# A change to a kernel

A Trainium2 kernel in raw Bass. Each change is traced through the code before it is run; then its result is given, and at the end why.

## The inputs

From the reference program:

~~~python
D_MODEL = 1024
BATCH = 1
SEQ = 512
DEPTH = 4
CHUNK = 64
N_MIXERS = 3
CONV_A_WIDTH = 31
CONV_C_WIDTH = 3
SGU_BLOCK = 128
SGU_HEADS = 8
SGU_WIDTH = 2 * D_MODEL
SGU_GROUP = SGU_WIDTH // SGU_HEADS
D_FF = -(-8 * D_MODEL // (3 * 256)) * 256
D_PLE = 256
ALPHA = (2 * DEPTH) ** 0.25
BETA = (8 * DEPTH) ** -0.25
LN_EPS = 1e-5
N_A = (DEPTH + 2) // 3
N_B = (DEPTH + 1) // 3
N_C = DEPTH // 3
kernel_name = "interleaved_conv_sgu_shortconv_deepnorm_trunk"
_drawn_inputs = setup_inputs
def setup_inputs(seed: int = 0) -> dict:
    key = jax.random.key(seed)
    ks = jax.random.split(key, 32)
    f32 = jnp.float32
    def nrm(k, shape, scale):
        return jax.random.normal(k, shape, f32) * scale
    D, E = D_MODEL, SGU_WIDTH
    return {
        "x": nrm(ks[0], (BATCH, SEQ, D), 1.0),
        "p": nrm(ks[1], (DEPTH, BATCH, SEQ, D_PLE), 1.0),
        "a_w_pw1": nrm(ks[2], (N_A, D, 2 * D), D ** -0.5),
        "a_b_pw1": nrm(ks[3], (N_A, 2 * D), 0.02),
        "a_w_dw": nrm(ks[4], (N_A, CONV_A_WIDTH, D), CONV_A_WIDTH ** -0.5),
        "a_b_dw": nrm(ks[5], (N_A, D), 0.02),
        "a_ln_g": 1.0 + nrm(ks[6], (N_A, D), 0.02),
        "a_ln_b": nrm(ks[7], (N_A, D), 0.02),
        "a_w_pw2": nrm(ks[8], (N_A, D, D), BETA * D ** -0.5),
        "b_w_in": nrm(ks[9], (N_B, D, 2 * E), D ** -0.5),
        "b_b_in": nrm(ks[10], (N_B, 2 * E), 0.02),
        "b_ln_g": 1.0 + nrm(ks[11], (N_B, E), 0.02),
        "b_ln_b": nrm(ks[12], (N_B, E), 0.02),
        "b_w_s": nrm(ks[13], (N_B, SGU_HEADS, SGU_BLOCK, SGU_BLOCK), SGU_BLOCK ** -0.5),
        "b_b_s": 1.0 + nrm(ks[14], (N_B, SGU_HEADS, SGU_BLOCK), 0.02),
        "b_w_out": nrm(ks[15], (N_B, E, D), BETA * E ** -0.5),
        "c_w_in": nrm(ks[16], (N_C, D, 3 * D), D ** -0.5),
        "c_w_conv": nrm(ks[17], (N_C, CONV_C_WIDTH, D), CONV_C_WIDTH ** -0.5),
        "c_w_out": nrm(ks[18], (N_C, D, D), BETA * D ** -0.5),
        "ln1_g": 1.0 + nrm(ks[19], (DEPTH, D), 0.02),
        "ln1_b": nrm(ks[20], (DEPTH, D), 0.02),
        "ln2_g": 1.0 + nrm(ks[21], (DEPTH, D), 0.02),
        "ln2_b": nrm(ks[22], (DEPTH, D), 0.02),
        "ffn_w_gate": nrm(ks[23], (DEPTH, D, D_FF), D ** -0.5),
        "ffn_w_up": nrm(ks[24], (DEPTH, D, D_FF), D ** -0.5),
        "ffn_w_down": nrm(ks[25], (DEPTH, D_FF, D), BETA * D_FF ** -0.5),
        "ple_w_gate": nrm(ks[26], (DEPTH, D, D), D ** -0.5),
        "ple_w_proj": nrm(ks[27], (DEPTH, D_PLE, D), D_PLE ** -0.5),
        "ple_norm_g": 1.0 + nrm(ks[28], (DEPTH, D), 0.02),
    }
def setup_inputs(seed=0):
    import zlib
    import numpy as np
    out = dict(_drawn_inputs(seed))
    spreads = {}
    factors = {'a_b_pw1': 8.0,
     'a_b_dw': 8.0,
     'a_ln_g': 54.896,
     'a_ln_b': 55.532,
     'b_b_in': 8.0,
     'b_ln_g': 64.0,
     'b_ln_b': 64.0,
     'b_b_s': 64.0,
     'ple_norm_g': 3.228,
     'ln1_g': 3.374,
     'ln1_b': 3.429,
     'ln2_g': 3.327,
     'ln2_b': 3.459}
    for name, (base, spread) in spreads.items():
        noise = np.random.default_rng([zlib.crc32(name.encode()), seed]).standard_normal(out[name].shape)
        drawn = base * np.exp(spread * noise) if base else spread * noise
        out[name] = __import__('jax').numpy.asarray(drawn.astype(out[name].dtype))
    for name, factor in factors.items():
        out[name] = (out[name] * factor).astype(out[name].dtype)
    return out
~~~

## The kernel

This version passes the check below. Parts that the changes do not touch are left out, as marked.

~~~python
from contextlib import ExitStack
import concourse.bass as bass
from concourse import mybir
ALU = mybir.AluOpType
ACT = mybir.ActivationFunctionType
F32 = mybir.dt.float32
F32R = mybir.dt.float32r
P = 128
BANK = 512
D_MODEL = 1024
SEQ = 512
DEPTH = 4
CHUNK = 64
X_PIECES = ((0, 1), (1, 1), (2, 2), (4, 2), (6, 2))
TAPS_A = 31
TAPS_C = 3
PHASES = 4
ROWS = P // PHASES
# ... lines 19 to 32 stand in the diff
D_FF = 2816
D_PLE = 256
ALPHA = (2 * DEPTH) ** 0.25
EPS = 1e-5
DT = D_MODEL // P
FT = D_FF // P
ET = SGU_WIDTH // P
TT = SEQ // P
PAD = TAPS_A - 1
UK = 2
RING = 6
TILES = 4
# ... lines 45 to 50 left out
PAIR_UNITS = 2
SPLIT_AT = 2 * PLAIN
WORK = 3
class Group:
    def __init__(self, stage, index, g, unit, units, mark):
        self.stage, self.index, self.g, self.unit, self.units, self.mark = stage, index, g, unit, units, mark
# ... lines 57 to 61 left out
    def end(self):
        return self.mark + self.units - 1 + TILES
class Stage:
    def __init__(self, kind, layer, k_tiles):
        self.kind, self.layer, self.k_tiles = kind, layer, k_tiles
        self.groups = []
        self.src0 = self.gate0 = self.prod0 = self.norm = self.apply = self.out0 = None
def plan():
    stages, freed = [], {}
    at = {"unit": 0, "g": 0, "mark": 0, "x": DT, "gate": 0, "prod": 0, "halves": 0, "apply": 0, "whole": 0, "pair": 0}
    def stage(kind, layer, k_tiles, n_groups, source=DT, skip=None, first=0):
# ... lines 73 to 75 left out
        s.gate0, s.prod0 = at["gate"], at["prod"]
# ... lines 77 to 114 left out
    def write(s, tiles=DT):
        s.out0 = at["x"]
        at["x"] += tiles
    for layer in range(DEPTH):
        width = DT
# ... lines 120 to 127 stand in the diff
            table_g = at["g"]
            freed[table_g] = ("rowsum_saved", 1)
# ... lines 130 to 161 left out
def trunk(nc, ins, out):
    stages, totals, freed = plan()
# ... lines 164 to 167 left out
    with ctx:
        base = [nc.sbuf_base]
# ... lines 170 to 173 left out
        def also(name, words, dt, at):
            return nc.alloc_sbuf_tensor_at(name, [P, words], dt, offset=at)
        raw, raw_at = sb("raw", RING * UK * BANK)
        w_lo = also("w_lo", RING * UK * BANK, F32R, raw_at)
        w_hi, hi_at = sb("w_hi", RING * UK * BANK, F32R)
        w_hi_f32 = also("w_hi_f32", RING * UK * BANK, F32, hi_at)
        xf, _ = sb("xf", DT * SEQ)
        a_hi, a_at = sb("a_hi", DT * SEQ, F32R)
# ... lines 182 to 188 stand in the diff
        tmp, tmp_at = sb("tmp", 6 * SEQ)
        sums_lo = also("sums_lo", 2 * SEQ, F32R, tmp_at + 4 * 4 * SEQ)
        mean, mean_at = sb("mean", SEQ)
        var, _ = sb("var", SEQ)
        mean_var = also("mean_var", 2 * SEQ, F32R, mean_at)
        pair_sums = also("pair_sums", 2 * SEQ, F32, mean_at)
        rstd, rstd_at = sb("rstd", SEQ)
        ysum = also("ysum", SEQ, F32R, rstd_at)
# ... lines 197 to 207 left out
        def tiles(t, m, n=1, width=SEQ):
            return t[:, m * width:(m + n) * width]
        def tile3(t, m, n, width=SEQ):
            return tiles(t, m, n, width).rearrange("p (n s) -> p n s", n=n)
        def many(ap, n):
            return ap.rearrange("p (o w) -> p o w", o=1).broadcast_to([P, n, ap.shape[1]])
        def bank(g, j, n=1):
            b = (g % 2) * TILES + j
            return psum[:, b * BANK:(b + n) * BANK]
# ... lines 217 to 225 left out
            return bank(g, 0, TILES).rearrange("p (h q n s) -> p h q n s", h=2, q=2, n=2)[:, :, q]
        def by_tiles(grp):
# ... lines 228 to 234 stand in the diff
        def by_halves(t, m):
            return tiles(t, m, 2).rearrange("p (n h s) -> p h n s", n=2, h=2)
        def gate_lo(m):
            return (h_hi, DT + m) if m < 6 else (h_lo, DT + m - 6)
# ... lines 239 to 245 left out
        def col(name, vec, m=0):
            c = ROW0[name] + vec * DT + m
            return prm[:, c:c + 1]
        HL = FT
        CONV_AT = 8 * SEQ
        CW = PAD + SEQ + 2
        conv_x = h_f32[:, CONV_AT:CONV_AT + DT * CW].rearrange("p (m s) -> p m s", m=DT)
        CONV_Y = HL + 8
        PROJ, PROJ_SQ = DT, 0
        V_BIAS, ROW_SUM, B_S, W_T, W_S = HL + 10, HL + 14, HL + 16, HL + 18, HL + 20
        def u_tile(f):
            return (8 + f, h_hi, 8 + f) if f < FT - 8 else (HL + 8 + f - (FT - 8), h_lo, 8 + f - (FT - 8))
        p_raw = tile3(a_f32, 2, 2).rearrange("p n s -> p (n s)")
        pt_hi, pt_lo = tiles(a_hi, 4, 2), tiles(a_hi, 6, 2)
# ... lines 260 to 294 stand in the diff
            h, n_v = SEGMENTS[i][1], SEQ // PHASES
            return (0, n_v) if h is None else (h * n_v // 2, n_v // 2)
        def segment_bank(s, i, r):
            return bank(s.taps_g + i % 2, r)[:, 0:segment_span(i)[1]]
        def moves(s, i, groups):
            n, (v0, n_v) = SEGMENTS[i][0], segment_span(i)
            y = by_phase(tiles(h_f32, CONV_Y + QUADS[n]))
            return [(rows(y, r)[:, PHASES - 1 - j, v0:v0 + n_v], rows(segment_bank(s, i, r), j))
                    for r in groups for j in range(PHASES)]
        HIGH, LOW = (2, 3), (0, 1)
        def moved(s, i):
# ... lines 306 to 319 stand in the diff
            hi, lo = (tiles(h_hi, at + 2 * c, 2) for at in (SUM_HI, SUM_LO))
            return hi, lo
        def sum_f32(c):
            return tiles(h_f32, SUM_LO + 2 * c, 2).rearrange("p (n s) -> p n s", n=TILES)
# ... lines 324 to 375 left out
        def hi_freed(u):
            for s in stages:
                if s.kind == "ffn_pairs" and 0 <= u - s.groups[-1].unit - PAIR_UNITS < RING:
                    end = s.groups[-1].unit + PAIR_UNITS
# ... lines 380 to 383 left out
        def sem(name):
            return ctx.enter_context(nc.semaphore(name))
# ... lines 386 to 388 left out
        pe_done = sem("pe_done")
# ... lines 390 to 392 left out
        prod_ready = sem("prod_ready")
# ... lines 394 to 399 left out
        pair_out = sem("pair_out")
# ... lines 401 to 409 left out
        z_ready = sem("z_ready")
        sq_ready = sem("sq_ready")
# ... lines 412 to 427 left out
        half_std = sem("half_std")
        half_norm = sem("half_norm")
# ... lines 430 to 447 stand in the diff
        rms_done = sem("rms_done")
        rms_var = sem("rms_var")
# ... lines 450 to 464 left out
        rowsum_saved = sem("rowsum_saved")
        mix_done = sem("mix_done")
        uf_ready = sem("uf_ready")
# ... lines 468 to 473 left out
        const_ready = sem("const_ready")
# ... lines 475 to 481 left out
        out_landed = sem("out_landed")
        dve_step = sem("dve_step")
# ... lines 484 to 490 stand in the diff
                self.eng, self.s, self.n = eng, s, 0
            def add(self, ins_):
                ins_.then_inc(self.s, 1)
                self.n += 1
            def settle(self, back=0):
                if self.n > back:
                    self.eng.wait_ge(self.s, self.n - back)
# ... lines 498 to 521 left out
        def _(sp):
# ... lines 523 to 528 left out
            def parts_of(s, grp, k0):
                rows, whole = slice(k0, k0 + UK), slice(None)
# ... lines 531 to 553 left out
            def load_rows():
                n_dma = 0
                for name, n in ROW_LIST:
                    ap = ins[name]
                    ap = ap.rearrange("a b n -> (a b n)") if len(ap.shape) == 3 else ap.rearrange("a n -> (a n)")
                    rows = ap.rearrange("(r c) -> r c", c=P)
                    r, end = ROW0[name], ROW0[name] + n * DT
# ... lines 561 to 616 left out
        def _(pe):
# ... lines 618 to 634 left out
            def take_half(g):
                if g >= 2:
                    name, count = freed[g - 2]
# ... lines 638 to 645 left out
            def unit_by_k(s, grp, ku, waits, last=None, between=None):
                slot, by_token = (grp.unit + ku) % RING, s.kind == "sgu_v"
# ... lines 648 to 678 left out
            def unit_by_tile(s, grp, ku, waits):
                slot, by_token = (grp.unit + ku) % RING, s.kind == "sgu_v"
# ... lines 681 to 704 left out
            def centre(s):
                pe.wait_ge(moved_high, moved(s, CENTRE_IN - 1))
                pe.wait_ge(moved_low, moved(s, CENTRE_IN - 1))
                pe.wait_ge(ysum_ready, s.layer // 3 + 1)
                for h in range(2):
# ... lines 710 to 716 stand in the diff
                pe.wait_ge(conv_sums, 4 * (s.layer // 3) + 2 * h + 2)
                pe.matmul(hcol(half_bank(s, h, 1), h), ones[:, :], hcol(tiles(tmp, 4), h), start=True, stop=True)\
# ... lines 719 to 731 stand in the diff
                pe.wait_ge(pe_done, s.groups[-1].end())
                for i, (n, h) in enumerate(SEGMENTS):
                    if i < 2:
                        take_half(s.taps_g + i)
                    else:
                        pe.wait_ge(moved_high, moved(s, i - 2))
# ... lines 738 to 755 stand in the diff
                pe.wait_ge(y_ready, 2 * s.norm + h + 1)
# ... lines 757 to 760 left out
            def stats_half(s, h):
                sum_z, sum_sq = hcol(half_bank(s, h, 0), 0), hcol(half_bank(s, h, 1), 0)
# ... lines 763 to 776 left out
                pe.matmul(sum_sq, ones[:, :], hcol(tiles(tmp, 4), h), start=True, stop=True).then_inc(half_stats, 1)
# ... lines 778 to 788 left out
            def half_by_k(s, grp, ku, h, normed=None, between=None):
                slot = (grp.unit + ku) % RING
# ... lines 791 to 805 left out
            def half_by_tile(s, grp, ku, h, signal, normed=None):
                slot = (grp.unit + ku) % RING
# ... lines 808 to 936 left out
            def embed(s):
                name, count = freed[s.groups[0].g - 1]
# ... lines 939 to 1016 left out
        def _(act):
# ... lines 1018 to 1032 left out
            def pair_hi(u):
# ... lines 1034 to 1039 left out
                act.copy(s_hi, sums).then_inc(hi_ready, 1)
                split_end[0] = u + 1
            def split_to(end):
                for u in range(split_end[0], min(end, totals["unit"])):
                    split(u)
                split_end[0] = max(end, split_end[0])
            act.copy(ones_r[:, :], ones[:, :]).then_inc(prm_ready, 1)
            act.wait_ge(first_landed, 32)
            act.copy(hi_u[0][:, 0:BANK], raw_u[0][:, 0:BANK]).then_inc(first_hi, 1)
            for m in range(DT):
                if m == 1:
                    act.wait_ge(raw_landed[0], 32)
                    act.copy(hi_u[0][:, BANK:2 * BANK], raw_u[0][:, BANK:2 * BANK]).then_inc(hi_ready, 1)
# ... lines 1053 to 1056 left out
                act.copy(tiles(h_hi, m), tiles(xf, m)).then_inc(x_hi_ready, 1)
            split_to(RING)
            act.wait_ge(prm_t_done, ROW_TILES)
            act.copy(prm[:, 0:N_ROWS], psum[:, TILES * BANK:TILES * BANK + N_ROWS]).then_inc(prm_ready, 1)
            act.wait_ge(prm_ready, 2)
            def load_silu():
                own.settle()
                own.add(act.activation(small[:, 121:122], ones[:, 0:1], ACT.Silu))
# ... lines 1065 to 1101 stand in the diff
                    .then_inc(centre_saved, 1)
            def conv_squares(s):
                z0 = Z_READY * (s.layer // 3)
                act.wait_ge(z_ready, z0 + 3)
                act.activation(tiles(tmp, 0, TILES), tiles(h_f32, CONV_Y, TILES), ACT.Square).then_inc(sq_ready, 1)
            def conv_square(s, m):
                act.wait_ge(z_ready, Z_READY * (s.layer // 3) + m)
                act.activation(square(m), tiles(h_f32, CONV_Y + m), ACT.Square).then_inc(sq_ready, 1)
            def conv_half_square(s, i):
                m, h = QUADS[SEGMENTS[i][0]], SEGMENTS[i][1]
                act.wait_ge(z_ready, Z_READY * (s.layer // 3) + i + 2)
                act.activation(hcol(square(m), h), hcol(tiles(h_f32, CONV_Y + m), h), ACT.Square).then_inc(sq_ready, 1)
            def embed(s, k):
                act.wait_ge(pt_done, 2 * s.layer + k + 1)
                act.copy(tiles(pt_hi, k), bank(s.groups[0].g + 1, k)).then_inc(pt_hi_ready, 1)
# ... lines 1117 to 1156 left out
            def last_group(s):
# ... lines 1158 to 1172 left out
                half_root(s, 1)
                split_more()
# ... lines 1175 to 1193 stand in the diff
                half_root(s, 1)
                for q in range(TILES):
                    half_affine_pair(s, 1, q)
            def hi_of(ready, count, out, tile):
                act.wait_ge(ready, count)
                act.copy(out, tile).then_inc(x_hi_ready, 1)
# ... lines 1200 to 1205 left out
            def plain_hi(s, grp):
                act.wait_ge(prod_ready, s.prod0 + grp.index + 1)
                act.copy(tiles(h_hi, 2 * grp.index, 2), tiles(h_f32, HL + 2 * grp.index, 2)).then_inc(prod_hi, 1)
            def pairs_first(s, p):
                act.wait_ge(pe_done, s.groups[p].end())
                if PAIRS * s.layer + p >= 2:
                    act.wait_ge(pair_prod, PAIRS * s.layer + p - 1)
                act.copy(piece(pair_work(p), 1), piece(bank(s.groups[p].g, 0), 0)).then_inc(pair_first, 1)
            def pairs_gate(s, p):
                act.wait_ge(pair_out, PAIRS * s.layer + p + 1)
                gate = tiles(pair_work(p), 1)
                act.activation(gate, gate, ACT.Silu, scale=-1.0).then_inc(pair_gate, 1)
# ... lines 1218 to 1243 left out
            def hidden_split(s, ku):
                act.wait_ge(pe_done, s.groups[0].mark)
                act.wait_ge(pair_prod, PAIRS * s.layer + 2 * (ku - PLAIN) + 2)
                act.copy(tiles(h_hi, 2 * ku, 2), tiles(h_f32, HL + 2 * ku, 2)).then_inc(hidden_hi, 1)
            def epilogue(s, grp):
                g = grp.g
                if s.kind == "conv_in":
                    for i in range(2):
                        act.wait_ge(pe_done, grp.tile(2 + i))
# ... lines 1253 to 1267 stand in the diff
                        save_centre(s)
                        move(s, CENTRE_IN)
# ... lines 1270 to 1275 stand in the diff
                    act.copy(tiles(tmp, 2 * (g % 2), 2), bank(g, 0, 2)).then_inc(gate_ready, 1)
                if s.kind == "short_gate":
                    act.wait_ge(prod_ready, s.prod0 + grp.index + 1)
                    for m in range(TILES * grp.index, TILES * (grp.index + 1)):
                        act.copy(tiles(a_hi, m), tiles(h_f32, CONV_Y + m)).then_inc(x_hi_ready, 1)
                if s.kind == "sgu_u":
                    for j in range(TILES):
                        f = TILES * grp.index + j
                        act.wait_ge(pe_done, grp.tile(j))
                        ins_ = act.activation(tiles(h_f32, u_tile(f)[0]), bank(g, j), ACT.Gelu_apprx_tanh,
                                              bias=col("b_b_in", f // DT, f % DT))
                        own.add(ins_) if j < TILES - 1 else ins_.then_inc(gelu_u, 1)
# ... lines 1288 to 1365 left out
            for s in stages:
# ... lines 1367 to 1376 left out
                    ffn_in(s) if s.kind == "ffn_in" else ffn_pairs(s)
                    continue
# ... lines 1379 to 1389 stand in the diff
            act.copy(out_sb(*OUT_PARTS[1]), out_psum(*OUT_PARTS[1])).then_inc(out_copied, 1)
            act.wait_ge(out_t_done, 3)
            act.copy(out_sb(*OUT_PARTS[2])[:, 0:2], out_psum(*OUT_PARTS[2], 0, 2)).then_inc(out_last, 1)
        @block.vector
        def _(dve):
            own = Steps(dve, dve_step)
            def lo_of(ready, count, out_lo, x, out_hi):
                dve.wait_ge(ready, count)
                dve.tensor_tensor(out_lo, x, out_hi.bitcast(F32), ALU.subtract).then_inc(x_ready, 1)
# ... lines 1399 to 1453 left out
            def pair_product(s, p):
# ... lines 1455 to 1457 left out
                dve.tensor_tensor(tiles(h_f32, HL + SPLIT_AT + p), tiles(work, 0), tiles(work, 1), ALU.mult).then_inc(pair_prod, 1)
            def first_weight_lo(a, ready, done):
                dve.wait_ge(ready, 1)
                part = slice(a * BANK, (a + 1) * BANK)
                dve.tensor_tensor(lo_u[0][:, part], raw_u[0][:, part], hi_u[0][:, part].bitcast(F32), ALU.subtract)\
                   .then_inc(done, 1)
            for m in range(0, DT, UK):
# ... lines 1465 to 1471 left out
                for i in range(m, m + UK):
# ... lines 1473 to 1475 left out
                    lo_of(x_hi_ready, i + 1, tiles(h_lo, i), tiles(xf, i), tiles(h_hi, i))
            lo_to(RING)
# ... lines 1478 to 1488 stand in the diff
            def conv_bias(s, m):
# ... lines 1490 to 1498 stand in the diff
                for m in range(2):
                    own.add(dve.scalar_tensor_tensor(tiles(tmp, 4 + m), conv_tile(2 + m), conv_bias(s, 2 + m), conv_tile(m),
# ... lines 1501 to 1516 stand in the diff
                dve.scalar_tensor_tensor(y, y, conv_bias(s, m), part(mean[:, :]), ALU.add, ALU.subtract).then_inc(z_ready, 1)
            def conv_sums_of(s):
# ... lines 1519 to 1524 stand in the diff
                place_centred(s, 2)
                place_centred(s, 3)
                wait_moved(s, 2)
                place_centred(s, 4)
                dve.wait_ge(z_ready, z0 + 3)
# ... lines 1530 to 1536 stand in the diff
                own.add(dve.tensor_tensor(sum_z, sum_z, conv_tile(4), ALU.add))
                own.settle(back=1)
                own.add(dve.tensor_tensor(sum_sq, tiles(tmp, 0), tiles(tmp, 1), ALU.add))
# ... lines 1540 to 1592 stand in the diff
                half_scale(s, 1, 0)
                for q in range(1, TILES):
# ... lines 1595 to 1604 stand in the diff
                        dve.wait_ge(enter_done, TILES * (s.layer // 3) + 2 * q + 2)
# ... lines 1606 to 1608 left out
                    own.add(dve.scalar_tensor_tensor(z, z, ALPHA, pair_bank(grp.g, q, h), ALU.mult, ALU.add))
# ... lines 1610 to 1651 left out
            def half_sums_of(s, h):
# ... lines 1653 to 1655 left out
                for j in range(TILES if h == 0 else 0):
                    dve.wait_ge(z_pair, 4 * n + 2 * h + j // 2 + 1)
                    own.settle()
                    ins_ = dve.tensor_tensor(t5, t5, hcol(tiles(xf, TILES + j), h), ALU.add)
# ... lines 1660 to 1831 left out
            def gated_input(s, grp):
                gate = tiles(tmp, 2 * (grp.g % 2), 2)
                dve.wait_ge(gate_ready, s.gate0 + grp.index + 1)
                for i in range(2):
                    m = 2 * grp.index + i
                    ins_ = dve.scalar_tensor_tensor(conv_x[:, m, PAD:PAD + SEQ], bank(grp.g, i),
# ... lines 1838 to 1841 left out
            def sum_tokens(s, c):
                x = lambda part, h: tile3h(xf, TILES * part, TILES, h)
                out = sum_f32(c)
                if c == 0:
                    ins_ = dve.tensor_tensor(out, x(0, 0), x(0, 1), ALU.subtract)
                elif c == 1:
                    ins_ = dve.tensor_tensor(out, x(1, 1), x(0, 1), ALU.subtract)
                else:
                    dve.wait_ge(token_sums, TILES * s.layer + c)
                    ins_ = dve.scalar_tensor_tensor(out, sum_f32(c - 1), -1.0, x(c - 2, 0), ALU.mult, ALU.subtract)
# ... lines 1852 to 1904 left out
            def epilogue(s, grp):
# ... lines 1906 to 1910 left out
                if s.kind == "short_in":
                    m0 = 2 * grp.index
                    dve.wait_ge(gate_ready, s.gate0 + grp.index + 1)
                    dve.wait_ge(pe_done, grp.end())
                    dve.tensor_tensor(conv_x[:, m0:m0 + 2, PAD:PAD + SEQ], banks3(g, 2, 2),
                                      three(tiles(tmp, 2 * (g % 2), 2), 2), ALU.mult).then_inc(prod_ready, 1)
                    dve.wait_ge(prod_ready, s.prod0 + grp.index + 1)
                    own.settle()
                    convolve(s, m0, "c_w_conv", 0, 0, TAPS_C, TAPS_C, None)
# ... lines 1920 to 1931 stand in the diff
                        gated_input(s, s.groups[2])
# ... lines 1933 to 1952 stand in the diff
                        conv_sums_of(s)
                        conv_norm(s)
                if s.kind == "short_gate":
                    own.settle()
                    y4 = tiles(h_f32, CONV_Y + TILES * grp.index, 4)
                    dve.wait_ge(pe_done, grp.end())
                    dve.tensor_tensor(y4, y4, bank(g, 0, 4), ALU.mult).then_inc(prod_ready, 1)
                    for m in range(TILES * grp.index, TILES * (grp.index + 1)):
                        lo_of(x_hi_ready, s.out0 + m + 1, tiles(a_lo, m), tiles(h_f32, CONV_Y + m), tiles(a_hi, m))
                if s.kind == "sgu_v":
                    q = grp.index
                    vq = v[:, :, q * BANK:(q + 1) * BANK]
                    if q == 0:
                        dve.wait_ge(sgu_landed, 48)
                        dve.wait_ge(rowsum_done, 1)
                        dve.tensor_scalar(tiles(h_f32, ROW_SUM, 2), bank(s.table_g, 2, 2), float(D_MODEL), None,
                                          ALU.mult).then_inc(rowsum_saved, 1)
                        dve.wait_ge(rowsum_saved, 1)
                    dve.wait_ge(pe_done, grp.end())
# ... lines 1972 to 2087 left out
~~~

## The check

Each version is built for the chip and then run in the instruction-level simulator with its race detector on. The run must end, and the outputs must be finite and agree with the reference within bounds. A version can fail by a data race, a semaphore race, a deadlock, NaN or inf, wrong values, a read of memory that it has not written, or a refusal by the build. The simulator fills memory that was never written with NaN and refuses most reads of bytes that still belong to an earlier tile.

## Change 1, to the kernel above

~~~diff
--- before.py
+++ after.py
@@ -19,14 +19,15 @@
 STEPS = TAPS_A + PHASES - 1
 BLOCKS = TAPS_A + 2 * (PHASES - 1)
 QUADS = (2, 3, 4, 5, 6, 7)
-ACT_BLOCKS = 2
-A_BLOCKS = 3
-SEGMENTS = ((0, None), (1, None), (2, None), (3, None), (4, 0), (5, 0), (4, 1), (5, 1))
-WHOLE = 4
+A_BLOCKS = 4
+SEGMENTS = ((0, None), (1, None), (2, None), (3, None), (4, None), (5, 0), (5, 1))
+WHOLE = 5
+VECTOR_MOVES = 2
 CENTRE_IN, CENTRE_AT = 3, 20
-STATS_AT = 18
-Z_READY = 9
-DIAGS_A_UNIT = 6
+STATS_AT = 22
+LAST = len(SEGMENTS) - 1
+Z_READY = 3 + len(SEGMENTS) - 2
+SQ_READY = len(SEGMENTS) - 1
 SGU_BLOCK = 128
 SGU_HEADS = 8
 SGU_WIDTH = 2 * D_MODEL
@@ -120,8 +121,8 @@
         if layer % 3 == 0:
             s = stage("conv_in", layer, DT, 4)
             s.taps_g = at["g"]
-            freed[s.taps_g] = ("z_ready", Z_READY * (layer // 3) + Z_READY - 1)
-            freed[s.taps_g + 1] = ("z_ready", Z_READY * (layer // 3) + Z_READY)
+            for i in (LAST - 1, LAST):
+                freed[s.taps_g + i % 2] = ("moved_low", len(SEGMENTS) * (layer // 3) + i + 1)
             at["g"] += 2
             apply(s)
         elif layer % 3 == 1:
@@ -182,7 +183,6 @@
         a_lo, _ = sb("a_lo", DT * SEQ, F32R)
         rep, _ = sb("rep", ROWS)
         a_f32 = also("a_f32", 2 * DT * SEQ, F32, a_at)
-        a_blocks = also("a_blocks", 2 * DT * SEQ, F32R, a_at)
         h_hi, h_at = sb("h_hi", FT * SEQ, F32R)
         h_lo, _ = sb("h_lo", FT * SEQ, F32R)
         h_f32 = also("h_f32", 2 * FT * SEQ, F32, h_at)
@@ -228,7 +228,7 @@
             return grp.stage.kind in ("ffn_in", "ple_gate") and grp.index == 1
         def half_bank(s, h, i):
             if s.kind == "conv_in":
-                return bank(s.taps_g + h, 2 + i)
+                return bank(s.taps_g + (LAST + 1 + h) % 2, 2 + i)
             return bank(s.groups[-1].tail_g + 1, 2 * h + i)
         def centre_bank(s, h):
             return bank(s.groups[-1].g + 1, 2 * h if s.kind == "mixer_out" and s.layer % 3 == 0 else h)
@@ -260,35 +260,14 @@
         x_in = a_f32[:, 0:TT * D_MODEL]
         v = a_f32[:, 0:TT * SGU_WIDTH].rearrange("p (t e) -> p t e", t=TT)
         SPLIT_LOW = CONV_AT + DT * CW
-        SPLIT_HIGH = (CONV_Y + DT) * SEQ
-        N_LOW = (HL * SEQ - SPLIT_LOW) // CW
-        N_SPLIT = 2 * len(QUADS) - 3
         BLOCK_WORDS = BLOCKS * ROWS
-        H_BLOCKS = (len(QUADS) - A_BLOCKS) * BLOCK_WORDS
-        TAPS_AT = SPLIT_HIGH + (N_SPLIT - N_LOW) * CW - HL * SEQ
-        assert TAPS_AT + 2 * TAPS_A * DT <= HL * SEQ and CW <= 2 * SEQ and CW % PHASES == 0
-        assert 2 * A_BLOCKS * BLOCK_WORDS <= 2 * DT * SEQ and H_BLOCKS + CW <= CONV_AT
-        def conv_split(n, part):
-            slot = 2 * n + part - 1
-            if slot < 0:
-                return mean_var[:, 0:CW]
-            if slot < N_LOW:
-                at = SPLIT_LOW + slot * CW
-                return h_hi[:, at:at + CW]
-            if slot < N_SPLIT:
-                at = SPLIT_HIGH - HL * SEQ + (slot - N_LOW) * CW
-                return h_lo[:, at:at + CW]
-            return (h_hi, h_lo)[part][:, H_BLOCKS:H_BLOCKS + CW]
+        assert CW % PHASES == 0 and A_BLOCKS * BLOCK_WORDS <= 2 * DT * SEQ
+        assert SPLIT_LOW + (len(QUADS) - A_BLOCKS) * BLOCK_WORDS <= HL * SEQ
         def by_phase(ap):
             return ap.rearrange("p (v q) -> p q v", q=PHASES)
-        def phased(ap):
-            return ap.rearrange("p (q v) -> p q v", q=PHASES)
-        def tap_blocks(n, part):
-            t, i = (a_blocks, 2 * n + part) if n < A_BLOCKS else ((h_hi, h_lo)[part], n - A_BLOCKS)
-            return t[:, i * BLOCK_WORDS:(i + 1) * BLOCK_WORDS]
-        def tap_block(n, k, part, count=1):
-            at = (PHASES - 1 + k) * ROWS
-            return tap_blocks(n, part)[:, at:at + count * ROWS]
+        def tap_blocks(n):
+            t, at = (a_f32, n * BLOCK_WORDS) if n < A_BLOCKS else (h_f32, SPLIT_LOW + (n - A_BLOCKS) * BLOCK_WORDS)
+            return t[:, at:at + BLOCK_WORDS]
         def rows(ap, r):
             return ap[r * ROWS:(r + 1) * ROWS]
         def segment_span(i):
@@ -306,14 +285,11 @@
             return len(SEGMENTS) * (s.layer // 3) + i + 1
         def mean_bank(s):
             return bank(s.taps_g, 0, 2).rearrange("p (h s) -> p h s", h=2)[:, :, SEQ // PHASES:SEQ // PHASES + HALF]
-        SQUARES = DT + TILES
         def square(m):
-            return tiles(a_f32, SQUARES + m - TILES)
+            return tiles(h_f32, m - TILES)
         def prm_taps(s):
             c = ROW0["a_w_dw"] + s.layer // 3 * TAPS_A * DT
             return prm[:, c:c + TAPS_A * DT]
-        taps_hi = h_lo[:, TAPS_AT:TAPS_AT + TAPS_A * DT]
-        taps_lo = h_f32[:, HL * SEQ + TAPS_AT + TAPS_A * DT:HL * SEQ + TAPS_AT + 2 * TAPS_A * DT]
         SUM_HI, SUM_LO = SPLIT_AT + 2, SPLIT_AT + 2 + 2 * TILES
         assert SUM_LO + 2 * TILES <= FT
         def token_sum(c):
@@ -430,18 +406,12 @@
         half_hi = sem("half_hi")
         half_affine = sem("half_affine")
         half_lo = sem("half_lo")
-        blocks_ready = sem("blocks_ready")
         blocks_made = sem("blocks_made")
-        taps_hi_ready = sem("taps_hi_ready")
-        taps_lo_ready = sem("taps_lo_ready")
-        conv_hi_ready = sem("conv_hi_ready")
-        conv_lo_ready = sem("conv_lo_ready")
         conv_sums = sem("conv_sums")
         enter_done = sem("enter_done")
         taps_done = sem("taps_done")
         moved_high = sem("moved_high")
         moved_low = sem("moved_low")
-        no_blocks = sem("no_blocks")
         proj_sq = sem("proj_sq")
         proj_freed = sem("proj_freed")
         rms_sums = sem("rms_sums")
@@ -484,7 +454,7 @@
         act_step = sem("act_step")
         by_name = {"prod_ready": prod_ready, "gate_ready": gate_ready, "proj_freed": proj_freed, "gelu_u": gelu_u,
                    "vsum_ready": vsum_ready, "y_ready": y_ready, "z_pair": z_pair, "z_whole": z_whole, "z_ready": z_ready,
-                   "rowsum_saved": rowsum_saved, "uf_ready": uf_ready, "pair_out": pair_out}
+                   "moved_low": moved_low, "rowsum_saved": rowsum_saved, "uf_ready": uf_ready, "pair_out": pair_out}
         block = ctx.enter_context(nc.Block())
         class Steps:
             def __init__(self, eng, s):
@@ -710,7 +680,7 @@
                     last = pe.matmul(mean_bank(s)[:, h], ones_r[:, :], hcol(ysum, h), start=True, stop=True)
                 last.then_inc(centre_done, 1)
             def conv_stats(s, h):
-                pe.wait_ge(moved_high, moved(s, len(SEGMENTS) - 2 + h))
+                pe.wait_ge(moved_high, moved(s, LAST - 1 + h))
                 pe.wait_ge(conv_sums, 4 * (s.layer // 3) + 2 * h + 1)
                 pe.matmul(hcol(half_bank(s, h, 0), h), ones[:, :], hcol(tiles(tmp, 5), h), start=True, stop=True)\
                     .then_inc(half_stats, 1)
@@ -719,13 +689,10 @@
                     .then_inc(half_stats, 1)
             def quad_tap(s, i, e):
                 n, (v0, n_v) = SEGMENTS[i][0], segment_span(i)
-                at = e % PHASES * (CW // PHASES) + e // PHASES + v0
-                for w, x in ((0, 1), (1, 0), (0, 0)):
-                    for r in range(PHASES):
-                        moving = rows(conv_split(n, x), r)[:, at:at + n_v]
-                        block = rows(tap_blocks(n, w), r)[:, e * ROWS:e * ROWS + P]
-                        last = pe.matmul(segment_bank(s, i, r), block, moving, start=(e == 0 and (w, x) == (0, 1)),
-                                         stop=(e == STEPS - 1 and (w, x) == (0, 0)))
+                for r in range(PHASES):
+                    moving = rows(by_phase(conv_x[:, QUADS[n], :]), r)[:, e % PHASES, e // PHASES + v0:e // PHASES + v0 + n_v]
+                    block = rows(tap_blocks(n), r)[:, e * ROWS:e * ROWS + P]
+                    last = pe.matmul(segment_bank(s, i, r), block, moving, start=(e == 0), stop=(e == STEPS - 1))
                 return last
             def conv_taps(s):
                 c = s.layer // 3
@@ -738,18 +705,13 @@
                         pe.wait_ge(moved_low, moved(s, i - 2))
                     if i == CENTRE_IN + 1:
                         pe.wait_ge(centre_saved, c + 1)
-                    pe.wait_ge(conv_lo_ready, len(QUADS) * c + n + 1)
-                    if n < ACT_BLOCKS:
-                        pe.wait_ge(blocks_ready, ACT_BLOCKS * c + n + 1)
-                    else:
-                        pe.wait_ge(blocks_made, (len(QUADS) - ACT_BLOCKS) * c + n - ACT_BLOCKS + 1)
-                    if n >= A_BLOCKS:
-                        pe.wait_ge(no_blocks, c + 1)
+                    pe.wait_ge(prod_ready, s.prod0 + QUADS[n] // 2 + 1)
+                    pe.wait_ge(blocks_made, len(QUADS) * c + n + 1)
                     for e in range(STEPS):
                         last = quad_tap(s, i, e)
                         if i == CENTRE_IN and e == CENTRE_AT:
                             centre(s)
-                        if i == len(SEGMENTS) - 1 and e == STATS_AT:
+                        if i == LAST and e == STATS_AT:
                             conv_stats(s, 0)
                     last.then_inc(taps_done, 1)
             def centre_half(s, h):
@@ -1065,37 +1027,15 @@
             def load_sqrt():
                 own.settle()
                 own.add(act.activation(small[:, 120:121], ones[:, 0:1], ACT.Sqrt))
-            def no_block(t, at, count):
-                return act.activation(t[:, at * ROWS:(at + count) * ROWS].rearrange("p (n s) -> p n s", n=count),
-                                      many(rep[:, :], count), ACT.Copy, scale=0.0)
-            def no_blocks_of(t, n):
-                edge = PHASES - 1
-                no_block(t, 0, edge)
-                for i in range(1, n):
-                    no_block(t, i * BLOCKS - edge, 2 * edge)
-                return no_block(t, n * BLOCKS - edge, edge)
-            def block_tap(s, n, k):
-                c, m = s.layer // 3, QUADS[n]
-                act.activation(tap_block(n, k, 0), rep[:, :], ACT.Copy, scale=col("a_w_dw", c * TAPS_A + k, m))
-                ins_ = act.activation(tap_block(n, k, 1), rep[:, :], ACT.Copy, scale=taps_lo[:, k * DT + m:k * DT + m + 1])
-                if k + 1 == TAPS_A:
-                    ins_.then_inc(blocks_ready, 1)
-            def split_with_blocks(s, u):
-                split_to(u + 1)
-                i = u - s.groups[2].unit
-                if i == 0:
-                    act.wait_ge(taps_lo_ready, s.layer // 3 + 1)
-                    act.wait_ge(const_ready, 4 + PHASES)
-                    no_blocks_of(a_blocks, 2 * A_BLOCKS)
-                for j in range(DIAGS_A_UNIT * i, min(DIAGS_A_UNIT * (i + 1), ACT_BLOCKS * TAPS_A)):
-                    block_tap(s, j // TAPS_A, j % TAPS_A)
-            def conv_hi(s, n):
-                act.copy(phased(conv_split(n, 0)), by_phase(conv_x[:, QUADS[n], :])).then_inc(conv_hi_ready, 1)
             def move(s, i):
                 act.wait_ge(taps_done, moved(s, i))
                 for y, out_of in moves(s, i, HIGH):
                     last = act.copy(y, out_of)
                 last.then_inc(moved_high, 1)
+                if i < VECTOR_MOVES:
+                    for y, out_of in moves(s, i, LOW):
+                        last = act.copy(y, out_of)
+                    last.then_inc(moved_low, 1)
             def save_centre(s):
                 act.wait_ge(centre_done, s.layer // 3 + 1)
                 act.activation(mean[:, :].rearrange("p (h s) -> p h s", h=2), mean_bank(s), ACT.Copy, scale=2.0)\
@@ -1175,19 +1115,18 @@
                 for q in range(TILES):
                     half_affine_pair(s, 1, q)
             def conv_norm(s):
-                for i in (4, 5):
+                for i in range(WHOLE, LAST):
                     move(s, i)
-                    conv_half_square(s, i)
-                move(s, 6)
+                    if i < LAST - 1 or WHOLE == LAST - 1:
+                        conv_half_square(s, i)
                 load_sqrt()
                 half_moments(s, 0)
                 half_root(s, 0)
-                move(s, 7)
+                move(s, LAST)
                 load_silu()
-                conv_half_square(s, 6)
                 half_affine_pair(s, 0, 0)
                 half_affine_pair(s, 0, 1)
-                conv_half_square(s, 7)
+                conv_half_square(s, LAST)
                 half_affine_pair(s, 0, 2)
                 half_affine_pair(s, 0, 3)
                 half_moments(s, 1)
@@ -1253,15 +1192,8 @@
                         ins_ = act.activation(tiles(tmp, 2 * (g % 2) + i), bank(g, 2 + i), ACT.Sigmoid,
                                               bias=col("a_b_pw1", 2 * (s.layer // 3) + 1, 2 * grp.index + i))
                         own.add(ins_) if i == 0 else ins_.then_inc(gate_ready, 1)
-                    if grp.index == 0:
-                        act.copy(taps_hi, prm_taps(s)).then_inc(taps_hi_ready, 1)
                     if grp.index == 3:
                         act.wait_ge(pe_done, s.groups[-1].end())
-                        no_blocks_of(h_hi, len(QUADS) - A_BLOCKS)
-                        no_blocks_of(h_lo, len(QUADS) - A_BLOCKS).then_inc(no_blocks, 1)
-                        act.wait_ge(prod_ready, s.prod0 + 4)
-                        conv_hi(s, 4)
-                        conv_hi(s, 5)
                         split_more(AHEAD)
                         for i in range(CENTRE_IN):
                             move(s, i)
@@ -1270,6 +1202,8 @@
                         conv_squares(s)
                         conv_square(s, 4)
                         conv_square(s, 5)
+                        move(s, 4)
+                        conv_square(s, 6)
                         conv_norm(s)
                 if s.kind == "short_in":
                     act.wait_ge(pe_done, grp.tile(1))
@@ -1379,11 +1313,7 @@
                 for grp in s.groups:
                     if s.kind == "conv_in" and grp.index > 0:
                         for u in range(split_end[0], grp.unit + grp.units + LEAD):
-                            split_with_blocks(s, u)
-                            if u == s.groups[3].unit + s.groups[3].units + 1:
-                                act.wait_ge(prod_ready, s.prod0 + 3)
-                                for n in range(WHOLE):
-                                    conv_hi(s, n)
+                            split_to(u + 1)
                     split_to(grp.unit + grp.units + LEAD)
                     epilogue(s, grp)
             act.wait_ge(out_t_done, 2)
@@ -1478,11 +1408,6 @@
             dve.wait_ge(prm_ready, 2)
             def three(ap, n):
                 return ap.rearrange("p (n s) -> p n s", n=n)
-            def move_low(s, i):
-                dve.wait_ge(taps_done, moved(s, i))
-                for y, out_of in moves(s, i, LOW):
-                    last = dve.tensor_copy(y, out_of)
-                last.then_inc(moved_low, 1)
             def wait_moved(s, i):
                 dve.wait_ge(moved_high, moved(s, i))
                 dve.wait_ge(moved_low, moved(s, i))
@@ -1490,9 +1415,12 @@
                 return col("a_b_dw", s.layer // 3, m)
             def conv_tile(m, n=1):
                 return tiles(h_f32, CONV_Y + m, n)
+            def move_low(s, i):
+                dve.wait_ge(taps_done, moved(s, i))
+                for y, out_of in moves(s, i, LOW):
+                    last = dve.tensor_copy(y, out_of)
+                last.then_inc(moved_low, 1)
             def centre_sum(s):
-                move_low(s, 0)
-                move_low(s, 1)
                 own.settle()
                 wait_moved(s, 0)
                 wait_moved(s, 1)
@@ -1501,16 +1429,13 @@
                                                      ALU.add, ALU.add))
                 own.settle()
                 dve.tensor_tensor(ysum[:, :], tiles(tmp, 4), tiles(tmp, 5), ALU.add).then_inc(ysum_ready, 1)
-                move_low(s, 2)
             def make_blocks(s, n):
-                if n >= A_BLOCKS:
-                    dve.wait_ge(pe_done, s.groups[-1].end())
-                m = QUADS[n]
-                for part in range(2):
-                    taps = (taps_lo if part else prm_taps(s)).rearrange("p (k m) -> p k m", m=DT)[:, :, m:m + 1]
-                    last = dve.tensor_tensor(three(tap_block(n, 0, part, TAPS_A), TAPS_A), many(rep[:, :], TAPS_A),
-                                             taps.broadcast_to([P, TAPS_A, ROWS]), ALU.mult)
-                last.then_inc(blocks_made, 1)
+                blocks, edge = tap_blocks(n).rearrange("p (k s) -> p k s", k=BLOCKS), PHASES - 1
+                taps = prm_taps(s).rearrange("p (k m) -> p k m", m=DT)[:, :, QUADS[n]:QUADS[n] + 1]
+                own.add(dve.memset(blocks[:, 0:edge], 0.0))
+                own.add(dve.memset(blocks[:, BLOCKS - edge:BLOCKS], 0.0))
+                dve.tensor_tensor(blocks[:, edge:edge + TAPS_A], many(rep[:, :], TAPS_A),
+                                  taps.broadcast_to([P, TAPS_A, ROWS]), ALU.mult).then_inc(blocks_made, 1)
             def place_centred(s, m, h=None):
                 part = (lambda ap: ap) if h is None else (lambda ap: hcol(ap, h))
                 y = part(conv_tile(m))
@@ -1519,6 +1444,7 @@
                 c = s.layer // 3
                 z0 = Z_READY * c
                 sum_sq, sum_z, both = tiles(tmp, 4), tiles(tmp, 5), tiles(tmp, 4, 2)
+                move_low(s, 2)
                 dve.wait_ge(centre_saved, c + 1)
                 dve.tensor_tensor(three(conv_tile(0, 2), 2), three(conv_tile(0, 2), 2), many(mean[:, :], 2), ALU.subtract)\
                    .then_inc(z_ready, 1)
@@ -1530,7 +1456,7 @@
                 own.add(dve.tensor_tensor(both, conv_tile(0, 2), conv_tile(2, 2), ALU.add))
                 own.settle()
                 own.add(dve.tensor_tensor(sum_z, sum_sq, sum_z, ALU.add))
-                dve.wait_ge(sq_ready, 7 * c + 1)
+                dve.wait_ge(sq_ready, SQ_READY * c + 1)
                 own.add(dve.tensor_tensor(tiles(tmp, 0, 2), tiles(tmp, 0, 2), tiles(tmp, 2, 2), ALU.add))
                 dve.wait_ge(z_ready, z0 + 4)
                 own.settle(back=1)
@@ -1540,53 +1466,52 @@
                 move_low(s, 3)
                 wait_moved(s, 3)
                 place_centred(s, 5)
-                dve.wait_ge(sq_ready, 7 * c + 2)
+                dve.wait_ge(sq_ready, SQ_READY * c + 2)
                 own.settle()
                 own.add(dve.tensor_tensor(sum_sq, sum_sq, square(4), ALU.add))
                 dve.wait_ge(z_ready, z0 + 5)
                 own.add(dve.tensor_tensor(sum_z, sum_z, conv_tile(5), ALU.add))
-                dve.wait_ge(sq_ready, 7 * c + 3)
+                dve.wait_ge(sq_ready, SQ_READY * c + 3)
                 own.settle(back=1)
                 own.add(dve.tensor_tensor(sum_sq, sum_sq, square(5), ALU.add))
+                move_low(s, 4)
+                wait_moved(s, 4)
+                place_centred(s, 6)
+                dve.wait_ge(z_ready, z0 + 6)
+                own.settle()
+                own.add(dve.tensor_tensor(sum_z, sum_z, conv_tile(6), ALU.add))
+                dve.wait_ge(sq_ready, SQ_READY * c + 4)
+                own.add(dve.tensor_tensor(sum_sq, sum_sq, square(6), ALU.add))
             def move_half(s, i):
-                m, h = QUADS[SEGMENTS[i][0]], SEGMENTS[i][1]
                 move_low(s, i)
                 wait_moved(s, i)
-                place_centred(s, m, h)
+                place_centred(s, QUADS[SEGMENTS[i][0]], SEGMENTS[i][1])
             def add_half(s, i):
                 c, m, h = s.layer // 3, QUADS[SEGMENTS[i][0]], SEGMENTS[i][1]
-                last = i % 2 == 1
                 dve.wait_ge(z_ready, Z_READY * c + i + 2)
                 own.settle()
                 ins_ = dve.tensor_tensor(hcol(tiles(tmp, 5), h), hcol(tiles(tmp, 5), h), hcol(conv_tile(m), h), ALU.add)
-                ins_.then_inc(conv_sums, 1) if last else own.add(ins_)
+                ins_.then_inc(conv_sums, 1)
             def add_half_square(s, i):
                 c, m, h = s.layer // 3, QUADS[SEGMENTS[i][0]], SEGMENTS[i][1]
-                last = i % 2 == 1
-                dve.wait_ge(sq_ready, 7 * c + i)
+                dve.wait_ge(sq_ready, SQ_READY * c + i)
                 own.settle()
                 ins_ = dve.tensor_tensor(hcol(tiles(tmp, 4), h), hcol(tiles(tmp, 4), h), hcol(square(m), h), ALU.add)
-                ins_.then_inc(conv_sums, 1) if last else own.add(ins_)
+                ins_.then_inc(conv_sums, 1)
             def conv_norm(s):
-                move_half(s, 4)
-                add_half(s, 4)
-                add_half_square(s, 4)
                 move_half(s, 5)
                 add_half(s, 5)
                 add_half_square(s, 5)
-                move_half(s, 6)
-                add_half(s, 6)
                 half_root(s, 0)
                 half_scale(s, 0, 0)
                 half_scale(s, 0, 1)
-                move_half(s, 7)
-                add_half_square(s, 6)
-                add_half(s, 7)
+                move_half(s, 6)
+                add_half(s, 6)
                 half_lo_pair(s, 0, 0)
                 half_scale(s, 0, 2)
                 half_lo_pair(s, 0, 1)
                 half_scale(s, 0, 3)
-                add_half_square(s, 7)
+                add_half_square(s, 6)
                 half_lo_pair(s, 0, 2)
                 half_lo_pair(s, 0, 3)
                 half_root(s, 1)
@@ -1595,10 +1520,6 @@
                     half_scale(s, 1, q)
                     half_lo_pair(s, 1, q - 1)
                 half_lo_pair(s, 1, 3)
-            def conv_lo(s, n):
-                dve.wait_ge(conv_hi_ready, len(QUADS) * (s.layer // 3) + n + 1)
-                dve.tensor_tensor(phased(conv_split(n, 1)), by_phase(conv_x[:, QUADS[n], :]),
-                                  phased(conv_split(n, 0).bitcast(F32)), ALU.subtract).then_inc(conv_lo_ready, 1)
             def enter_half(s, grp, h):
                 for q in range(2):
                     if h == 0:
@@ -1920,12 +1841,12 @@
                 if s.kind == "conv_in":
                     w = ("a_w_dw", s.layer // 3 * TAPS_A)
                     if grp.index == 0:
-                        dve.wait_ge(taps_hi_ready, s.layer // 3 + 1)
-                        dve.tensor_tensor(taps_lo, prm_taps(s), taps_hi.bitcast(F32), ALU.subtract).then_inc(taps_lo_ready, 1)
                         gated_input(s, s.groups[0])
                         own.settle()
                         ahead = s.groups[3].unit + s.groups[3].units + LEAD
                         convolve(s, 0, *w, 0, 10, TAPS_A, "a_b_dw", lo_end_at=ahead)
+                        make_blocks(s, 0)
+                        make_blocks(s, 1)
                         gated_input(s, s.groups[1])
                         convolve(s, 0, *w, 10, 21, TAPS_A, "a_b_dw", fresh=False, lo_end_at=ahead)
                     if grp.index == 2:
@@ -1933,20 +1854,14 @@
                         ahead = s.groups[3].unit + s.groups[3].units + LEAD
                         lo_more()
                         convolve(s, 0, *w, 21, 24, TAPS_A, "a_b_dw", fresh=False, lo_end_at=ahead)
-                        conv_lo(s, 0)
-                        conv_lo(s, 1)
+                        make_blocks(s, 2)
                         lo_more()
                         convolve(s, 0, *w, 24, TAPS_A, TAPS_A, "a_b_dw", fresh=False, lo_end_at=ahead)
-                        conv_lo(s, 2)
-                        make_blocks(s, 2)
+                        make_blocks(s, 3)
                         gated_input(s, s.groups[3])
-                        conv_lo(s, 3)
-                        make_blocks(s, 3)
-                        conv_lo(s, 4)
-                        conv_lo(s, 5)
                         make_blocks(s, 4)
+                        make_blocks(s, 5)
                         lo_to(ahead)
-                        make_blocks(s, 5)
                         lo_more(AHEAD)
                         centre_sum(s)
                     if grp.index == 3:
~~~

### Trace

1. The diff in order, without judgement.
 - Constants: `A_BLOCKS = 4`, seven `SEGMENTS`, `VECTOR_MOVES = 2`, `LAST`, `Z_READY`, `SQ_READY`.
 - `freed` for the two tap groups moves from `z_ready` to `moved_low`.
 - `a_blocks`, the hi/lo splits of `conv_x` and the split taps disappear.
 - `half_bank` gets a new parity; `tap_blocks` is fp32 in `a_f32` and `h_f32`; `square` moves to `h_f32` tiles 0 to 3.
 - Seven semaphores are dropped, and `moved_low` joins `by_name`.
 - PE: one fp32 matmul per row group in place of three; the waits become `prod_ready` and `blocks_made`.
 - ACT: block making and `conv_hi` go; `move` also does LOW for i<2; `conv_norm` is reshaped.
 - DVE: `make_blocks` builds all six; `conv_sums_of`, `add_half` and `conv_norm` are recounted; `conv_lo` goes.

2. Space and shapes. BLOCKS = 31+6 = 37, so BLOCK_WORDS = 1184. Four blocks take 4736 of the 8192 words of `a_f32`. CW = 544 and SPLIT_LOW = 4096+4352 = 8448; two more blocks end at 10816, below 11264. For e=33 the block slice is 1056:1184, exactly the end. The moving slice is phase 1, columns 8:136 of 136; for the half with v0=64 it is 72:136. Both asserts hold. No allocation grows.

3. Is fp32 legal on PE here? `ones` and `tmp` already form an fp32 matmul in `conv_stats`. Each matmul of a tap writes 128 or 64 fp32 columns in one bank, and different row groups r go to different banks, as the Trainium skill demands for row tiles. `start=(e == 0)` opens each accumulation, `stop` at e=33. Closed.

4. `z_ready` per layer: tiles 0 and 1 jointly 1, tiles 2 and 3 reach 3, tiles 4, 5, 6 reach 4, 5, 6, and the halves 7 and 8. Z_READY = 3+7-2 = 8. `conv_half_square` waits z0+i+2, giving 7 and 8. `sq_ready`: the four squares 1, tiles 4, 5, 6 give 2, 3, 4, halves 5 and 6; SQ_READY = 6, and `add_half_square` waits for i = 5, 6. `conv_sums` gives sum, square, sum, square = 4, matching `4 * c + 2 * h + 1` and `+ 2`. All counts agree.

5. `moved_low` has two incrementing engines. Can one wait be met by either? ACT gives 1 and 2. DVE passes `wait_moved(s, 0)` and `wait_moved(s, 1)` in `centre_sum`, so it has seen 2 before `move_low(s, 2)` gives 3. In layer 3 ACT's 8th increment comes after the whole first conv stage, whose 7th fed the halves ACT has normalised. The increments are ordered.

6. Deadlock. Segment 2 waits for move 0, segment 3 for move 1, both on ACT. Inside segment 3 at e=20, `centre` needs move 2 and `ysum_ready`. DVE issues `ysum_ready` in `centre_sum`, then `move_low(s, 2)` opens `conv_sums_of` before the wait on `centre_saved`. ACT does move 2, save_centre, move 3, squares, squares 4 and 5, move 4, square 6. DVE needs `sq_ready` 3 before `move_low(s, 4)`, and ACT gives that before its own move 4. Segment 6 at e=22 needs move 5 and two sums; ACT's loop over range(5, 6) performs move 5 and, since WHOLE equals LAST-1, half square 5. Everything proceeds.

7. Banks. `half_bank` for h=0 is taps_g + 7%2, the group that segment 5 left, banks 2 and 3; segment 6 runs in taps_g+0. PE has waited `moved_high` for segment 5, which covers exactly r=2,3. For h=1 it is taps_g+0 after move 6. Releasing on `moved_low` 6 and 7 covers banks 0 and 1; the HIGH reads are covered by PE's own `conv_stats` waits. `mean_bank` is saved before segment 4 through `centre_saved`. No open access remains.

8. Overlaps. ACT's `half_affine_pair` and DVE's `half_lo_pair` presumably fill the `a` buffers, whose writing lines are left out; segments 0 to 3, the only readers of blocks there, are complete before segment 5's statistics. Squares in `h_f32` words 0:2048 replace conv_in's source, after ACT's `pe_done` wait on the last group; `conv_x` starts at 4096. Blocks 4 and 5 lie between `conv_x` and `HL * SEQ`. In layer 0, `make_blocks(s, 0)` overwrites `x_in`, whose transposes precede group 0's last unit, and `gated_input` waits for `gate_ready`.

9. Do PE waits cover the blocks? The memsets signal `dve_step`, the product signals `blocks_made`. VectorE is strict FIFO by the Trainium skill, and the next op waits for the pipe to drain, so the later product's increment follows the edges; `move` likewise signals on its last copy. `conv_x`: QUADS[n]//2+1 gives 2 to 4, one per gated group.

10. `rep` is now read first by DVE in group 0. The removed ACT code held `act.wait_ge(const_ready, 4 + PHASES)`, which reached DVE through `conv_hi_ready`. The printed DVE lines show `dve.wait_ge(prm_ready, 2)` only, and that follows the transposes. Whether another DVE wait, or the producer of `rep`, closes this lies in left-out lines. By time `rep` is made long before, so the exposure is an unordered read, not stale data. This stays open and unproven.

11. Arithmetic: fp32 products replace a three-term split of the same convolution, so accuracy should not fall. Block columns and phases are indexed as in the removed code.

12. Forecast: counts, banks, capacity and cycles all close. The riskiest new access is DVE's early read of `rep`; the printed chain through `prm_ready` covers it only if left-out lines carry the constants. No printed line shows a certain failure, so a pass is expected, with a data race as the alternative.

Verdict before the run: it passes the check (chance of passing: 60 in 100).

### Result

The version failed with a data race.

~~~text
RaceCondition: Single-core race (core 0)
READ(rep_56) without proper synchronization with prior op WRITE(rep_56) which is Pool instruction #13, but this READ is only synchronized with Pool instructions through #8.
Prior Instruction I-1430 :  PL TensorScalarAffineSelect out=[dt.float32@rep_56_set:[[32, 128], [1, 32]]] in=[R[Pool_val_1065353216_1431], dt.float32@rep_56_set:[[32, 128], [1, 32]]] base=-96 pattern=[[-1, 32]] channel_multiplier=1 compare_op=AluOpType.not_equal fill_value=nan  update:S[const_ready]++1
Current Instruction I-23327 : DVE TensorTensor out=[dt.float32@a_f32_57_set+96:[[8192, 128], [1, 992]]] in=[dt.float32@rep_56_set:[[32, 128], [0, 31], [1, 32]], dt.float32@prm_69_set+306:[[896, 128], [8, 31], [0, 32]]] op=AluOpType.mult  update:S[blocks_made]++1
~~~

## Trying a fix

Step 10 names this fault. The DVE TensorTensor in `make_blocks` reads `rep` while synchronized only through Pool #8; the last write is #13, an affine select that increments `const_ready`. The removed wait on `4 + PHASES` must return before that read, now on DVE itself.

~~~diff
--- before.py
+++ after.py
@@ -1431,4 +1431,5 @@
                 dve.tensor_tensor(ysum[:, :], tiles(tmp, 4), tiles(tmp, 5), ALU.add).then_inc(ysum_ready, 1)
             def make_blocks(s, n):
+                dve.wait_ge(const_ready, 4 + PHASES)
                 blocks, edge = tap_blocks(n).rearrange("p (k s) -> p k s", k=BLOCKS), PHASES - 1
                 taps = prm_taps(s).rearrange("p (k m) -> p k m", m=DT)[:, :, QUADS[n]:QUADS[n] + 1]
~~~

The wait uses the count that ACT used before its own read of `rep`, so DVE should be ordered after Pool #13. All six block builds of both conv layers pass through this one place. Pool makes constants early and likely waits for nothing from DVE here, so a deadlock is improbable. The main risk is a later fault, in banks or reused buffers, that the first race hid; the recounted semaphores argue against one. Chance of passing: 77 in 100.

The patched version passed the check.

The run confirms that ordering `make_blocks` after `const_ready` clears the race and that no other fault stops the check; the patched version was not run on a chip. It cures the fault and keeps the whole change. The wait also holds the two memsets, which do not read `rep`. "the last write is #13" is more than the message says: it names a prior write. That Pool waits for nothing here was a guess at left-out lines.

## Why change 1 failed

The Trainium skill's architecture page gives the rule: engines run in parallel and synchronize only through semaphores. Before the change, DVE's first product came after `conv_lo`, whose wait on `conv_hi_ready` followed ACT's wait in `split_with_blocks`, so DVE inherited the order. On a chip the hazard is real by that rule; how likely stale data would be is not shown; not run.

The trace in hindsight. Step 10 found the place and the deleted wait, then left it "open and unproven" and set it aside with "By time `rep` is made long before". The check judges order, not elapsed time, so that sentence closes nothing. Step 12 then let "a pass is expected" rest on unseen lines.

The printed diff was enough to lean the other way. The only `const_ready` wait printed was in the removed block. The printed `prm_ready` increments come from ACT copies with no printed wait on `const_ready`, and the printed waits before the new read name no Pool product.

Step 8 says that the transposes of `x_in` "precede group 0's last unit"; the lines of those transposes are left out, and the patched version's run raised no objection. Step 9 rests the memsets' order on DVE's FIFO and the pipe drain; the drain, by the skill that the step names, is no data-visibility fence. The run raised nothing there either. Step 1 miscounts: the diff drops six semaphores, not seven, since `blocks_made` stays; this had no part in the failure.

To carry over. When a change deletes a wait, or moves a reader to another engine or an earlier place, list what still orders each affected reader, directly or through another engine's wait, after the last write of what it reads; distance in time does not count.
